# Small parameter loads moved from the Activation queue to the SP queue, with the two pre-norm gain transposes split between start-up and the setup turn

A Trainium2 kernel in raw Bass, reviewed for correctness before it was run.

## The reference

~~~python
import math
import jax, jax.numpy as jnp
from jax import lax
import numpy as np
D_MODEL = 2048
BATCH = 1
SEQ = 256
DEPTH = 1
CHUNK = 64
EPS = 1e-6
GMLP_BLOCK = 128
GMLP_WIDTH = D_MODEL // 2
GMLP_GROUPS = 8
GMLP_GROUP_DIM = GMLP_WIDTH // GMLP_GROUPS
HEAD_DIM = 64
N_Q_HEADS = 16
N_KV_HEADS = 4
GQA_GROUP = N_Q_HEADS // N_KV_HEADS
WINDOW = 128
WINDOW_CHUNKS = WINDOW // CHUNK
Q_WIDTH = N_Q_HEADS * HEAD_DIM
KV_WIDTH = N_KV_HEADS * HEAD_DIM
N_BUCKETS = 32
MAX_DISTANCE = 128
D_FF = 4 * D_MODEL
CONV_WIDTH = 3
OFF_U = 0
OFF_V = OFF_U + GMLP_WIDTH
OFF_Q = OFF_V + GMLP_WIDTH
OFF_K = OFF_Q + Q_WIDTH
OFF_KV = OFF_K + KV_WIDTH
OFF_GA = OFF_KV + KV_WIDTH
OFF_GB = OFF_GA + D_MODEL
IN_COLS = OFF_GB + D_MODEL
kernel_name = "hybrid_gmlp_swa_sink_block"
def rms_norm(x, g):
    xf = x.astype(jnp.float32)
    y = xf * lax.rsqrt(jnp.mean(xf * xf, axis=-1, keepdims=True) + EPS)
    return (y * g.astype(jnp.float32)).astype(x.dtype)
def layer_norm(x, g, b):
    xf = x.astype(jnp.float32)
    mu = jnp.mean(xf, axis=-1, keepdims=True)
    var = jnp.mean(jnp.square(xf - mu), axis=-1, keepdims=True)
    y = (xf - mu) * lax.rsqrt(var + EPS)
    return (y * g.astype(jnp.float32) + b.astype(jnp.float32)).astype(x.dtype)
def t5_bucket(rel):
    nb = N_BUCKETS // 2
    ret = (rel > 0).astype(jnp.int32) * nb
    n = jnp.abs(rel)
    max_exact = nb // 2
    nf = jnp.maximum(n, 1).astype(jnp.float32)
    large = max_exact + (jnp.log(nf / max_exact) / math.log(MAX_DISTANCE / max_exact)
                         * (nb - max_exact)).astype(jnp.int32)
    large = jnp.minimum(large, nb - 1)
    return ret + jnp.where(n < max_exact, n, large)
def gmlp_branch(u, v, ln_v_g, ln_v_b, w_spatial, b_spatial):
    b, s, _ = v.shape
    v = layer_norm(v, ln_v_g, ln_v_b)
    vb = v.reshape(b, s // GMLP_BLOCK, GMLP_BLOCK, GMLP_GROUPS, GMLP_GROUP_DIM)
    pos = jnp.arange(GMLP_BLOCK)
    mask = (pos[None, :] // CHUNK) <= (pos[:, None] // CHUNK)
    ws = jnp.where(mask[None], w_spatial, jnp.zeros((), w_spatial.dtype))
    sp = jnp.einsum('gij,bnjgc->bnigc', ws, vb) + b_spatial.T[None, None, :, :, None]
    return u * sp.reshape(b, s, GMLP_WIDTH)
def swa_branch(q, k, v, rel_bias, sinks):
    b, s, _ = q.shape
    nc = s // CHUNK
    kw = WINDOW_CHUNKS * CHUNK
    qc = q.reshape(b, nc, CHUNK, N_KV_HEADS, GQA_GROUP, HEAD_DIM)
    pad = (WINDOW_CHUNKS - 1) * CHUNK
    def band(t):
        tp = jnp.pad(t, ((0, 0), (pad, 0), (0, 0)))
        tp = tp.reshape(b, nc + WINDOW_CHUNKS - 1, CHUNK, N_KV_HEADS, HEAD_DIM)
        parts = [tp[:, w:w + nc] for w in range(WINDOW_CHUNKS)]
        return jnp.concatenate(parts, axis=2)
    kb, vb = band(k), band(v)
    scores = jnp.einsum('bcqhgd,bckhd->bchgqk', qc, kb).astype(jnp.float32) / math.sqrt(HEAD_DIM)
    qi = jnp.arange(CHUNK)[:, None]
    kj = jnp.arange(kw)[None, :]
    rel = kj - pad - qi
    bias = rel_bias.astype(jnp.float32)[t5_bucket(rel)]
    bias = jnp.transpose(bias, (2, 0, 1)).reshape(N_KV_HEADS, GQA_GROUP, CHUNK, kw)
    scores = scores + bias[None, None]
    key_pos = jnp.arange(nc)[:, None] * CHUNK + jnp.arange(kw)[None, :] - pad
    valid = (key_pos >= 0)[None, :, None, None, None, :]
    scores = jnp.where(valid, scores, jnp.float32(-1e30))
    sink = sinks.astype(jnp.float32).reshape(N_KV_HEADS, GQA_GROUP)[None, None, :, :, None, None]
    m = jnp.maximum(jnp.max(scores, axis=-1, keepdims=True), sink)
    p = jnp.exp(scores - m)
    probs = p / (jnp.sum(p, axis=-1, keepdims=True) + jnp.exp(sink - m))
    out = jnp.einsum('bchgqk,bckhd->bcqhgd', probs.astype(v.dtype), vb)
    return out.reshape(b, s, Q_WIDTH)
def conv_ffn(h, w_up, conv_w, w_down):
    s = h.shape[1]
    up = h @ w_up
    upp = jnp.pad(up, ((0, 0), (CONV_WIDTH - 1, 0), (0, 0)))
    conv = sum(upp[:, i:i + s] * conv_w[i] for i in range(CONV_WIDTH))
    gate, val = conv[..., :D_FF], conv[..., D_FF:]
    return (jax.nn.gelu(gate, approximate=True) * val) @ w_down
def setup_inputs(seed: int = 0) -> dict:
    key = jax.random.key(seed)
    ks = jax.random.split(key, 20)
    f32 = jnp.float32
    nrm = lambda k, shp, sc: jax.random.normal(k, shp, f32) * sc
    return {
        "x": nrm(ks[0], (BATCH, SEQ, D_MODEL), 1.0),
        "ln_pre_mix": 1.0 + nrm(ks[1], (D_MODEL,), 0.05),
        "w_in": nrm(ks[2], (D_MODEL, IN_COLS), D_MODEL ** -0.5),
        "ln_v_g": 1.0 + nrm(ks[3], (GMLP_WIDTH,), 0.05),
        "ln_v_b": nrm(ks[4], (GMLP_WIDTH,), 0.02),
        "w_spatial": nrm(ks[5], (GMLP_GROUPS, GMLP_BLOCK, GMLP_BLOCK), GMLP_BLOCK ** -0.5),
        "b_spatial": 1.0 + nrm(ks[6], (GMLP_GROUPS, GMLP_BLOCK), 0.1),
        "rel_bias": nrm(ks[7], (N_BUCKETS, N_Q_HEADS), 0.2),
        "sinks": nrm(ks[8], (N_Q_HEADS,), 0.5),
        "w_a_out": nrm(ks[9], (GMLP_WIDTH, D_MODEL), GMLP_WIDTH ** -0.5),
        "w_b_out": nrm(ks[10], (Q_WIDTH, D_MODEL), Q_WIDTH ** -0.5),
        "w_o": nrm(ks[11], (D_MODEL, D_MODEL), D_MODEL ** -0.5),
        "ln_post_mix": 1.0 + nrm(ks[12], (D_MODEL,), 0.05),
        "ln_pre_ffn": 1.0 + nrm(ks[13], (D_MODEL,), 0.05),
        "w_up": nrm(ks[14], (D_MODEL, 2 * D_FF), D_MODEL ** -0.5),
        "conv_w": nrm(ks[15], (CONV_WIDTH, 2 * D_FF), CONV_WIDTH ** -0.5),
        "w_down": nrm(ks[16], (D_FF, D_MODEL), D_FF ** -0.5),
        "ln_post_ffn": 1.0 + nrm(ks[17], (D_MODEL,), 0.05),
    }
def reference(x, ln_pre_mix, w_in, ln_v_g, ln_v_b, w_spatial, b_spatial, rel_bias, sinks,
              w_a_out, w_b_out, w_o, ln_post_mix, ln_pre_ffn, w_up, conv_w, w_down,
              ln_post_ffn):
    for _ in range(DEPTH):
        h = rms_norm(x, ln_pre_mix)
        proj = h @ w_in
        z = jax.nn.gelu(proj[..., OFF_U:OFF_Q], approximate=True)
        u, v_sg = z[..., :GMLP_WIDTH], z[..., GMLP_WIDTH:]
        q = proj[..., OFF_Q:OFF_K]
        k = proj[..., OFF_K:OFF_KV]
        v = proj[..., OFF_KV:OFF_GA]
        gate_a = jax.nn.sigmoid(proj[..., OFF_GA:OFF_GB])
        gate_b = jax.nn.sigmoid(proj[..., OFF_GB:])
        y_a = gmlp_branch(u, v_sg, ln_v_g, ln_v_b, w_spatial, b_spatial) @ w_a_out
        y_b = swa_branch(q, k, v, rel_bias, sinks) @ w_b_out
        mix = (gate_a * y_a + gate_b * y_b) @ w_o
        x = x + rms_norm(mix, ln_post_mix)
        h2 = rms_norm(x, ln_pre_ffn)
        x = x + rms_norm(conv_ffn(h2, w_up, conv_w, w_down), ln_post_ffn)
    return x
_drawn_inputs = setup_inputs
def setup_inputs(seed=0):
    import zlib
    import numpy as np
    out = dict(_drawn_inputs(seed))
    spreads = {}
    factors = {'ln_v_b': 5.617, 'sinks': 8.0}
    for name, (base, spread) in spreads.items():
        noise = np.random.default_rng([zlib.crc32(name.encode()), seed]).standard_normal(out[name].shape)
        drawn = base * np.exp(spread * noise) if base else spread * noise
        out[name] = __import__('jax').numpy.asarray(drawn.astype(out[name].dtype))
    for name, factor in factors.items():
        out[name] = (out[name] * factor).astype(out[name].dtype)
    return out
~~~

## The kernel before

This version passed the check below.

Parts that the change does not touch are left out, as marked.

~~~python
import math
from contextlib import ExitStack
import concourse.bass as bass
from concourse import mybir
ALU = mybir.AluOpType
ACT = mybir.ActivationFunctionType
AX = mybir.AxisListType
F32 = mybir.dt.float32
F32R = mybir.dt.float32r
P = 128
S = 256
T = S // P
D = 2048
KD = D // P
GW = 1024
G8 = GW // P
CHUNK = 64
HD = 64
HQ = 16
HKV = 4
REP = HQ // HKV
QW = HQ * HD
KVW = HKV * HD
BUCKETS = 32
FF = 4 * D
EPS = 1e-6
OFF_V = GW
OFF_Q = 2 * GW
OFF_GA = OFF_Q + QW + 2 * KVW
REL = 192
UNIT = 2048
HALF = UNIT // 2
RAW = 4
RING = 4
GC = 256
SW = 1024
N_VSG = 0
N_QKV = N_VSG + KD
N_U = N_QKV + 2 * 2 * (QW + 2 * KVW) // GC
N_GATE = N_U + 2 * 2 * GW // GC
N_Y = N_GATE + 2 * 2 * 2 * D // GC
N_WO = N_Y + 2 * 2 * D // GC
N_UP = N_WO + 2 * KD
N_DOWN = N_UP + 2 * 2 * 2 * FF // GC
N_END = N_DOWN + 2 * FF // P
G_QKV = 0
G_U = G_QKV + (QW + 2 * KVW) // GC
G_GATE = G_U + GW // GC
G_Y = G_GATE + 2 * D // GC
G_UP = G_Y + 2 * D // GC
G_END = G_UP + 2 * FF // GC
XCHUNKS = ((0, 256), (256, 512), (512, 1024), (1024, 2048))
TR_AT = {0: (0, 1), 1: (2, 3), 3: (4, 5), 4: (6, 7), 7: (8, 9), 8: (10, 11), 9: (12, 13), 10: (14, 15)}
def block_program(nc, x, ln_pre_mix, w_in, ln_v_g, ln_v_b, w_spatial, b_spatial, rel_bias, sinks, w_a_out, w_b_out,
                  w_o, ln_post_mix, ln_pre_ffn, w_up, conv_w, w_down, ln_post_ffn, bucket_onehot, out):
    x = x.rearrange("b s d -> (b s) d")
    out = out.rearrange("b s d -> (b s) d")
    bias_rows = nc.dram_tensor("bias_rows", (CHUNK, HQ * REL), F32, kind="Internal").ap()
# ... lines 59 to 61 left out
    with ExitStack() as ctx:
        def sb(name, shape, dt=F32):
            return ctx.enter_context(nc.sbuf_tensor(name, shape, dt))
        def sem(name):
            return ctx.enter_context(nc.semaphore(name))
        raw = sb("raw", [P, RAW, UNIT])
        w_hi = sb("w_hi", [P, RING, HALF], F32R)
        w_lo = sb("w_lo", [P, RING, HALF], F32R)
        actT = sb("actT", [P, KD, 2, S], F32R)
        xs = sb("xs", [P, RING, 2, S], F32R)
        ident = sb("ident", [P, P])
        gvec = sb("gvec", [P, 2, KD])
        convw = sb("convw", [P, 3, 2 * FF // P])
        relb = sb("relb", [BUCKETS, HQ])
        onehot = sb("onehot", [BUCKETS, REL])
        sink_nat = sb("sink_nat", [P, HQ])
        sink = sb("sink", [P, HQ])
        rrow = sb("rrow", [P, S])
        stat = sb("stat", [P, 96])
# ... lines 81 to 97 left out
        bias = region(17792, HQ, 2 * CHUNK)
        bsp = region(19840, G8, P)
        wsT = region(20864, G8, P)
        mask0 = region(21888, P)
# ... lines 102 to 109 left out
        xn = region(9600, T, D)
        gnat = region(14720, 2, P)
        convnat = region(14976, 3, P)
        relperm = region(13696, HQ)
        lnvg = region(15744, GW)
        lnvb = region(16768, GW)
        biasrow = region(9600, REL)
        wsn = region(22144, G8, P)
        spat = region(3328, T, P)
        junk_mix = region(13696, 2 * T, SW)
# ... lines 120 to 134 left out
        ps = ctx.enter_context(nc.psum_tensor("ps", [P, 8, 512], F32))
        raw_landed = [sem(f"raw_landed{i}") for i in range(RAW)]
        x_landed = [sem(f"x_landed{i}") for i in range(len(XCHUNKS))]
        first_half_landed = sem("first_half_landed")
        small = {k: sem(f"{k}_landed") for k in ("relb", "onehot", "gmix", "gffn", "convw", "ws", "sink", "bsp",
                                                 "lnvg", "lnvb", "gain", "gain2")}
        bias_stored = sem("bias_stored")
        bias_landed = [sem(f"bias_landed{i}") for i in range(2)]
# ... lines 143 to 155 left out
        bias_out = sem("bias_out")
        setup_tr = sem("setup_tr")
        setup_cp = sem("setup_cp")
        sq_done = sem("sq_done")
        tot_done = sem("tot_done")
# ... lines 161 to 199 left out
        MIX_IN, LNV, MIX_OUT, FFN_IN, FFN_OUT = 0, 2, 4, 6, 8
        SWEEP_MIX, SWEEP_FFN = 10, 14
        ZSUM, ZNEG = 18, 20
        WARM, WARM_OUT = 28, 29
        ROOT, RECIP = 32, 64
        MAX, TOP, SHIFT, SINKEXP, SUM, DEN, RDEN = range(7)
        ATT = (10, 9)
        SHIFTED = (6, 5)
        XC = 512
        CONV = 6
        YS = 3
# ... lines 211 to 214 left out
        block = ctx.enter_context(nc.Block())
        @block.sync
        def _(sp):
            def load(m, slot, src):
                if not (isinstance(m, int) and m == 0):
                    sp.wait_ge(lo_ready, 8 * m + (2 * slot - 6))
                dst = raw[:, slot, :].rearrange("p (k c) -> p k c", k=src.shape[1])
                sp.dma_start(dst, src).then_inc(raw_landed[slot], 16)
            def load_x(i):
                c0, c1 = XCHUNKS[i]
                sp.dma_start(xn[:, :, c0:c1], x[:, c0:c1].rearrange("(t p) d -> p t d", p=P)).then_inc(x_landed[i], 16)
            def units_a(m, w, c0, c1):
                for s in range(RAW):
                    load(m, s, w[:, s % 2 * 8:s % 2 * 8 + 8, bass.ds((c0, c1)[s // 2], GC)])
            def units_b(m, w, i, c0):
                for s in range(RAW):
                    load(m, s, w[:, bass.ds(8 * i + 2 * s, 2), c0:c0 + SW])
            load_x(0)
            for half, landed in enumerate((first_half_landed, raw_landed[0])):
                sp.dma_start(raw[:, 0, half * HALF:(half + 1) * HALF], w_in[:, half, OFF_V:OFF_V + SW]).then_inc(landed, 16)
            for s, chunk in ((1, 1), (2, 2), (3, 3)):
                if s < 3:
                    load_x(chunk)
                load(0, s, w_in[:, 2 * s:2 * s + 2, OFF_V:OFF_V + SW])
            load_x(3)
            units_b(1, w_in, 1, OFF_V)
            for base, turns, off in ((N_QKV // 8, (QW + 2 * KVW) // (2 * GC), OFF_Q),
                                     (N_U // 8, GW // (2 * GC), 0), (N_GATE // 8, 2 * D // (2 * GC), OFF_GA)):
                with sp.Fori(0, turns) as i:
                    units_a(i + base, w_in, i * (2 * GC) + off, i * (2 * GC) + (off + GC))
            with sp.Fori(0, D // (2 * GC)) as i:
                for s in range(RAW):
                    load(i + N_Y // 8, s, (w_a_out, w_b_out)[s % 2][:, :, bass.ds(i * (2 * GC) + s // 2 * GC, GC)])
            for sweep in range(2):
                for i in range(KD // 8):
                    units_b(N_WO // 8 + sweep * (KD // 8) + i, w_o, i, sweep * SW)
            with sp.Fori(0, FF // GC) as i:
                units_a(i + N_UP // 8, w_up, i * GC, i * GC + FF)
            for sweep in range(2):
                with sp.Fori(0, FF // P // 8) as i:
                    units_b(i + (N_DOWN // 8 + sweep * (FF // P // 8)), w_down, i, sweep * SW)
            pieces = [(0, 0, SW), (0, SW, D), (1, 0, SW), (1, SW, SW + SW // 2), (1, SW + SW // 2, D)]
            for i, (t, c0, c1) in enumerate(pieces):
                sp.wait_ge(fin, i + 1)
                sp.dma_start(out[t * P:(t + 1) * P, c0:c1], x1[:, t, c0:c1]).then_inc(out_stored, 16)
            sp.wait_ge(out_stored, 16 * len(pieces))
        @block.gpsimd
        def _(pool):
            pool.memset(stat[:, WARM:WARM + 1], 1.0).then_inc(warm_set, 1)
            pool.memset(ident[:], 0.0).then_inc(pool_done, 1)
            pool.wait_ge(pool_done, 1)
            pool.affine_select(out=ident[:], in_=ident[:], compare_op=ALU.not_equal, fill=1.0, base=0,
                               pattern=[[-1, P]], channel_multiplier=1).then_inc(ident_ready, 1)
            pool.memset(kT[:, :, 0:CHUNK], 0.0).then_inc(pool_done, 1)
# ... lines 269 to 271 left out
            pool.memset(mask0[0:CHUNK, 0:CHUNK], -1e30).then_inc(pool_done, 1)
            pool.wait_ge(small["ws"], 16)
            pool.memset(wsn[0:CHUNK, :, CHUNK:P], 0.0).then_inc(pool_done, 1)
        @block.scalar
        def _(act):
# ... lines 277 to 285 left out
            def split_xs(m, h, src):
                act.wait_ge(half_used, 8 * m + (h - RING + 1))
                act.activation(xs[:, h % RING, 0, :], src, ACT.Copy)
                split(m, h)
            def copy_out(g, bank, used):
                act.wait_ge(half_used, used)
                if not (isinstance(g, int) and g == 0):
                    act.wait_ge(summed, g)
                act.activation(lo_part, ps[:, bank:bank + 2, S:2 * S], ACT.Copy).then_inc(copied, 1)
            def split_x(k):
                act.wait_ge(tr_done, k + 1)
                act.activation(actT[:, k, 0, :], ps[:, k % 4, 0:S], ACT.Copy, scale=gvec[:, 0, k:k + 1]).then_inc(hi_split, 1)
            def split_rows(which, before, quarter):
                for k in range(4 * quarter, 4 * quarter + 4):
                    act.wait_ge(tr_done, before + k + 1)
                    act.activation(actT[:, k, 0, :], ps[:, 4 + k % 4, 0:S], ACT.Copy, scale=gvec[:, which, k:k + 1])\
                       .then_inc(hi_split, 1)
            def square(src, junk, col, done_sem=None):
                act.activation(junk, src, ACT.Square, accum_out=stat[:, col:col + 1]).then_inc(sq_done, 1)
            def root(col, t, before):
                act.wait_ge(ms_done, before + t + 1)
                act.activation(stat[:, ROOT + col + t:ROOT + col + t + 1], stat[:, col + t:col + t + 1], ACT.Sqrt)\
                   .then_inc(rt_done, 1)
            def load_root_table(i):
                act.activation(stat[:, WARM_OUT + i:WARM_OUT + i + 1], stat[:, WARM:WARM + 1], ACT.Sqrt)
            act.dma_start(gnat[0:KD, 0, :], ln_pre_mix.rearrange("(k p) -> k p", p=P)).then_inc(small["gmix"], 16)
            act.dma_start(gnat[0:KD, 1, :], ln_pre_ffn.rearrange("(k p) -> k p", p=P)).then_inc(small["gffn"], 16)
            act.dma_start(relb[:], rel_bias).then_inc(small["relb"], 16)
            act.dma_start(onehot[:], bucket_onehot).then_inc(small["onehot"], 16)
            act.wait_ge(warm_set, 1)
            load_root_table(0)
            act.wait_ge(setup_cp, 1)
            for k in (0, 1):
                split_x(k)
            for h in (0, 1):
                split(0, h, fresh=True)
            for k in (2, 3):
                split_x(k)
            for h in (2, 3):
                split(0, h, fresh=True)
            act.dma_start(wsn, w_spatial.rearrange("g i j -> i g j")).then_inc(small["ws"], 16)
            act.dma_start(convnat, conv_w.rearrange("i (t p) -> t i p", p=P)).then_inc(small["convw"], 16)
            act.dma_start(sink_nat[:], sinks.partition_broadcast(P)).then_inc(small["sink"], 16)
            act.dma_start(bsp, b_spatial.partition_broadcast(P)).then_inc(small["bsp"], 16)
            act.dma_start(lnvg, ln_v_g.partition_broadcast(P)).then_inc(small["lnvg"], 16)
            act.dma_start(lnvb, ln_v_b.partition_broadcast(P)).then_inc(small["lnvb"], 16)
            for h, k in ((4, 4), (5, None), (6, 6), (7, None)):
                if k is not None:
                    split_x(k)
                    split_x(k + 1)
                split(0, h)
            for h, k in ((0, 8), (1, 10), (2, 12), (3, 14), (4, None), (5, None), (6, None), (7, None)):
                if k is not None:
                    split_x(k)
                    split_x(k + 1)
                split(1, h)
                if h in (3, 4):
                    act.wait_ge(x_landed[len(XCHUNKS) - 1], 16)
                    if h == 4:
                        act.wait_ge(sq_done, 1)
                    square(xn[:, h - 3, :], xs[:].rearrange("p r a s -> p (r a s)"), MIX_IN + h - 3)
                if h == 5:
                    for t in range(T):
                        root(MIX_IN, t, 0)
            for i in range((N_U - N_QKV) // 8):
                m = i + N_QKV // 8
                for h in range(8):
                    split(m, h)
                    if i == 0 and h == 3:
                        for t in range(T):
                            act.wait_ge(rs_done, t + 1)
                            act.wait_ge(half_used, N_QKV)
# ... lines 358 to 396 left out
            ins.then_inc(k_dup, 1)
            act.wait_ge(small["sink"], 16)
            act.activation(sink[:].rearrange("p (k a b) -> p k a b", a=2, b=2),
                           sink_nat[:].rearrange("p (k b a) -> p k a b", a=2, b=2), ACT.Copy).then_inc(sink_ready, 1)
            for h in range(8):
                split(m + 1, h)
# ... lines 403 to 406 left out
            def gate_turn(kv, n, first=False):
# ... lines 408 to 411 left out
                if first:
                    act.wait_ge(v_cp, 2)
                    act.wait_ge(z_step, 4 * T)
                    act.wait_ge(setup_cp, 4)
                else:
                    act.wait_ge(pv_mm, j)
# ... lines 418 to 442 left out
            def y_turn(i, first=False):
                m = i + N_Y // 8
                g = 4 * i + G_Y
                for h in range(8):
# ... lines 447 to 464 left out
                    if h == (4 if first else 3):
                        if first:
                            act.wait_ge(scaled, G_Y)
                        for off in (0, KD):
                            part = gates[:, bass.ds(4 * i + off, 4), :]
                            act.activation(part, part, ACT.Sigmoid).then_inc(sig_done, 1)
# ... lines 471 to 478 left out
            for t in range(T):
                act.dma_start(x2[:, t, :], x[t * P:(t + 1) * P, :]).then_inc(x2_landed[t], 16)
            act.dma_start(gain, ln_post_mix.partition_broadcast(P)).then_inc(small["gain"], 16)
            for sweep in range(2):
                for i in range(2):
# ... lines 484 to 500 left out
            for t in range(T):
# ... lines 502 to 506 left out
                root(MIX_OUT, t, 2 * T)
            split_rows(1, KD, 0)
            split(m, 3)
            for quarter in range(1, 4):
                split_rows(1, KD, quarter)
            def gelu_of(it):
                act.wait_ge(conv_step, 2 * CONV * it + CONV)
# ... lines 514 to 550 left out
            act.wait_ge(ff_done, FF // GC)
            act.dma_start(gain2, ln_post_ffn.partition_broadcast(P)).then_inc(small["gain2"], 16)
            with act.Fori(1, FF // P // 8) as i:
                down_turn(0, i)
# ... lines 555 to 566 left out
        def _(dve):
# ... lines 568 to 581 left out
                dve.tensor_tensor(dst, dst, rrow[:].unsqueeze(1).broadcast_to([P, 2, S]), ALU.mult).then_inc(scaled, 1)
            def mean_square(col, width, t, sem, count):
                dve.wait_ge(sem, count)
                c = stat[:, col + t:col + t + 1]
                dve.tensor_scalar(c, c, 1.0 / width, EPS, ALU.mult, ALU.add).then_inc(ms_done, 1)
            def recip(col, t, before):
                dve.wait_ge(rt_done, before + t + 1)
                dve.reciprocal(stat[:, RECIP + col + t:RECIP + col + t + 1], stat[:, ROOT + col + t:ROOT + col + t + 1])\
                   .then_inc(rs_done, 1)
                dve.wait_ge(rs_done, before + t + 1)
            def split_x(k):
                dve.wait_ge(hi_split, k + 1)
                dve.scalar_tensor_tensor(out=actT[:, k, 1, :], in0=ps[:, k % 4, 0:S], scalar=gvec[:, 0, k:k + 1],
                                         in1=actT[:, k, 0, :].bitcast(F32), op0=ALU.mult,
                                         op1=ALU.subtract).then_inc(lo_split, 1)
            def split_rows(which, before, quarter):
                for k in range(4 * quarter, 4 * quarter + 4):
                    dve.wait_ge(hi_split, before + k + 1)
                    dve.scalar_tensor_tensor(out=actT[:, k, 1, :], in0=ps[:, 4 + k % 4, 0:S],
                                             scalar=gvec[:, which, k:k + 1], in1=actT[:, k, 0, :].bitcast(F32),
                                             op0=ALU.mult, op1=ALU.subtract).then_inc(lo_split, 1)
            def total(col, sweep_col, t, sq_before):
                dve.wait_ge(sq_done, sq_before + T + t + 1)
                dve.tensor_tensor(stat[:, col + t:col + t + 1], stat[:, sweep_col + t:sweep_col + t + 1],
                                  stat[:, sweep_col + T + t:sweep_col + T + t + 1], ALU.add).then_inc(tot_done, 1)
            dve.wait_ge(setup_tr, 1)
            dve.tensor_copy(gvec[:], ps[:, 4, 0:2 * KD].rearrange("p (a k) -> p a k", a=2)).then_inc(setup_cp, 1)
            for k in (0, 1):
                split_x(k)
            for h in (0, 1):
                split(0, h)
            for k in (2, 3):
                split_x(k)
            for h in (2, 3):
                split(0, h)
            for h, k in ((4, 4), (5, None), (6, 6), (7, None)):
                if k is not None:
                    split_x(k)
                    split_x(k + 1)
                split(0, h)
            for h, k in ((0, 8), (1, 10), (2, 12), (3, 14), (4, None), (5, None), (6, None), (7, None)):
                if k is not None:
                    split_x(k)
                    split_x(k + 1)
                split(1, h)
                if h == 4:
                    for t in range(T):
                        mean_square(MIX_IN, D, t, sq_done, t + 1)
                if h == 5:
                    for t in range(T):
                        recip(MIX_IN, t, 0)
                        col = RECIP + MIX_IN + t
                        dve.tensor_copy(rrep[:, t, :], stat[:, col:col + 1].broadcast_to([P, P])).then_inc(rrep_done, 1)
                if h == 6:
                    dve.wait_ge(small["relb"], 16)
                    dve.tensor_copy(relperm[0:BUCKETS].rearrange("p (k a b) -> p k a b", a=2, b=2),
                                    relb[:].rearrange("p (k b a) -> p k a b", a=2, b=2)).then_inc(rb_perm, 1)
            dve.wait_ge(pool_done, 4)
            outs = [qT[:, 2 * g:2 * g + 2, :] for g in range(QW // GC)] + [ksum, vT[:, :, CHUNK:]]
# ... lines 641 to 655 left out
                            mean_square(LNV, GW, t, sq_done, T + t + 1)
                    if i == 1 and h == 6:
                        for t in range(T):
                            recip(LNV, t, T)
                            dve.tensor_scalar(zv[:, t, :], zv[:, t, :], stat[:, ZNEG + t:ZNEG + t + 1],
                                              stat[:, RECIP + LNV + t:RECIP + LNV + t + 1], ALU.add,
                                              ALU.mult).then_inc(z_step, 1)
                    if i > 0 and h == 3:
                        add_scaled(2 * i - 1, 2, outs[2 * i - 1])
                    if i == 1 and h == 3:
                        dve.wait_ge(bias_mm, 1)
                        dve.tensor_copy(biasrow[0:HQ], ps[0:HQ, 4, 0:REL]).then_inc(bias_out, 1)
                    if h == 7:
                        add_scaled(2 * i, 0, outs[2 * i])
            m = N_U // 8
            for h in range(8):
                split(m, h)
                if h == 3:
                    add_scaled(G_U - 1, 2, outs[G_U - 1])
                if h == 4:
                    dve.wait_ge(small["lnvg"], 16)
                    for t in range(T):
                        dve.wait_ge(z_step, T + t + 1)
                        dve.tensor_tensor(zv[:, t, :], zv[:, t, :], lnvg, ALU.mult).then_inc(z_step, 1)
                if h == 5:
                    dve.wait_ge(setup_tr, 2)
                    dve.tensor_copy(convw[:], ps[:, 6, 0:3 * P].rearrange("p (i t) -> p i t", i=3)).then_inc(setup_cp, 1)
                    dve.wait_ge(setup_tr, 3)
                    dve.tensor_copy(wsT[:, 0:4, :], ps[:, 7, :].rearrange("j (g i) -> j g i", i=P)).then_inc(setup_cp, 1)
                if h == 7:
                    add_scaled(G_U, 0, uT[:, 0:2, :])
            for h in range(8):
                split(m + 1, h)
                if h == 0:
                    for c in range(2):
                        dve.wait_ge(v_tr, c + 1)
                        dve.tensor_copy(vband[:, :, c * P:(c + 1) * P],
                                        ps[:, 4 + c, :].rearrange("k (c d) -> k c d", d=P)).then_inc(v_cp, 1)
                if h == 1:
                    dve.wait_ge(setup_tr, 4)
                    dve.tensor_copy(wsT[:, 4:8, :], ps[:, 6, :].rearrange("j (g i) -> j g i", i=P)).then_inc(setup_cp, 1)
                if h == 3:
                    add_scaled(G_U + 1, 2, uT[:, 2:4, :])
                if h == 5:
                    dve.wait_ge(small["lnvb"], 16)
                    for t in range(T):
                        dve.wait_ge(z_step, 2 * T + t + 1)
                        dve.tensor_tensor(zv[:, t, :], zv[:, t, :], lnvb, ALU.add).then_inc(z_step, 1)
                if h == 7:
                    add_scaled(G_U + 2, 0, uT[:, 4:6, :])
            def pv_copy(kv, n):
                dve.wait_ge(pv_mm, 2 * kv + (n + 1))
                dve.tensor_copy(qT[:, bass.ds(2 * kv, 2), n * P:(n + 1) * P],
                                ps[:, 6, 0:2 * P].rearrange("d (a q) -> d a q", a=2)).then_inc(pv_out, 1)
            def gate_turn(kv, n, first=False):
# ... lines 711 to 739 left out
                dve.wait_ge(att, at + 1)
                dve.tensor_tensor(soft[:, TOP, :], soft[:, MAX, :], sink[:, heads], ALU.max).then_inc(att, 1)
                dve.wait_ge(att, at + 2)
                dve.tensor_tensor(sc, sc, spread(TOP), ALU.subtract).then_inc(att, 1)
                dve.tensor_tensor(soft[:, SHIFT, :], sink[:, heads], soft[:, TOP, :], ALU.subtract).then_inc(att, 1)
                split(m, 4)
                split(m, 5)
# ... lines 747 to 757 left out
                if first:
                    dve.wait_ge(small["bsp"], 16)
                    dve.wait_ge(u_gelu, 1)
                dve.wait_ge(spatial, j + 1)
                dve.tensor_tensor(spat, ps[:, 7, 0:S].rearrange("c (t i) -> c t i", t=T),
                                  bsp[:, j, :].unsqueeze(1).broadcast_to([P, T, P]), ALU.add).then_inc(sp_step, 1)
                dve.wait_ge(sp_step, 2 * j + 1)
                dve.tensor_tensor(uT[:, j, :].rearrange("c (t i) -> c t i", t=T),
# ... lines 766 to 771 left out
            def branch(g, bank, c, which, is_out=False):
# ... lines 773 to 778 left out
                else:
                    dve.wait_ge(y_step, done + 1)
                    add_out(g, bank, ysum)
                    dve.wait_ge(summed, g + 1)
                    dve.tensor_tensor(ysum, ysum, gates[:, bass.ds(2 * c + KD, 2), :], ALU.mult).then_inc(y_step, 1)
                    dve.wait_ge(y_step, done + 2)
                    dve.tensor_tensor(gates[:, bass.ds(2 * c, 2), :], ysum, yprod, ALU.add).then_inc(y_step, 1)
            def y_turn(i, first=False):
                m = i + N_Y // 8
                g = 4 * i + G_Y
                for h in range(8):
# ... lines 790 to 800 left out
                    if h == 2 and first:
                        pv_copy(HKV - 1, 1)
                        add_scaled(g - 1, 2, gates[:, 2 * KD - 2:2 * KD, :])
                    if h == 3 and not first:
                        branch(g - 1, 2, 2 * i - 1, 1)
# ... lines 806 to 823 left out
            for sweep in range(2):
                for i in range(2):
                    m = N_WO // 8 + 2 * sweep + i
                    for h in range(8):
# ... lines 828 to 833 left out
                        if sweep == 1 and i == 0 and h == 3:
                            dve.wait_ge(small["gain"], 16)
                            for t in range(T):
                                sweep_out(4, t, x1[:, t, 0:SW], gain[:, 0:SW], 2 * T)
# ... lines 838 to 858 left out
            residual(1)
            split_rows(1, KD, 0)
            split_rows(1, KD, 1)
            sweep_out(0, 1, x1[:, 1, SW:D], gain[:, SW:D], 3 * T)
            residual(2)
            split_rows(1, KD, 2)
            split(m, 3)
            residual(3)
            split_rows(1, KD, 3)
            for half in (gsum, vsum):
                ins = dve.memset(half[:, :, 0:2], 0.0)
            ins.then_inc(halo, 1)
            dve.wait_ge(halo, 1)
            def conv(g, local, it, src, dst, tile0):
# ... lines 873 to 877 left out
                def w(i, a):
                    return convw[:, i, bass.ds(2 * it + (tile0 + a), 1)]
                for a in range(2):
                    dve.tensor_scalar(dst[:, a, :], src[:, a, 2:2 + S], w(2, a), None, ALU.mult).then_inc(conv_step, 1)
# ... lines 882 to 934 left out
            def down_turn(sweep, i, first=False):
                m = i + (N_DOWN // 8 + sweep * (FF // P // 8))
                for h in range(8):
# ... lines 938 to 941 left out
                    if first and sweep == 1 and h == 3:
                        dve.wait_ge(small["gain2"], 16)
                        for t in range(T):
                            sweep_out(4, t, yn[0][:, t, :], gain2[:, 0:SW], 5 * T)
# ... lines 946 to 971 left out
        def _(pe):
# ... lines 973 to 1008 left out
            def half_v(k):
# ... lines 1010 to 1013 left out
                for xpart, wpart in ((x_hi, w_hi), (x_lo, w_hi), (x_hi, w_lo)):
                    if wpart is w_lo:
                        pe.wait_ge(lo_ready, k + 1)
                    for t in range(T):
                        for c in range(2):
                            ins = pe.matmul(ps[:, 4 + 2 * t + c, :], xpart[:, t * P:(t + 1) * P],
                                            wpart[:, slot, c * 512:(c + 1) * 512],
                                            start=(k == 0 and xpart is x_hi and wpart is w_hi),
                                            stop=(k == KD - 1 and wpart is w_lo))
                ins.then_inc(half_used, 1)
            def turn_x(k):
# ... lines 1025 to 1029 left out
                for t in range(T):
                    ins = pe.transpose(ps[:, k % 4, t * P:(t + 1) * P], xn[:, t, k * P:(k + 1) * P], ident[:])
                ins.then_inc(tr_done, 1)
            def bank_free(g):
                if not (isinstance(g, int) and g < 2):
                    pe.wait_ge(summed, g - 1)
            def group_turn(m, g, after=None, rows=None):
                for h in range(8):
                    if rows is not None and h < 4:
                        rows(h)
                    if h % 4 == 0:
                        bank_free(g + h // 4)
                    half_a(m, h, h % 4 * 4, 0, KD - 1, h // 4 * 2)
                    if after and h in after:
                        after[h]()
            def rows(src, before, ready, counts, banks_read=None):
                def ahead(h):
                    for k in range((0, 8, 12, 16)[h], (8, 12, 16, 16)[h]):
                        if k >= 4:
                            pe.wait_ge(lo_split, before + k - 3)
                        for t in range(T):
                            if k % 4 == 0:
                                pe.wait_ge(ready, counts(k // 4, t))
                            ins = pe.transpose(ps[:, 4 + k % 4, t * P:(t + 1) * P], src[:, t, k * P:(k + 1) * P], ident[:])
                        ins.then_inc(tr_done, 1)
                    if h == 0 and banks_read is not None:
                        pe.wait_ge(*banks_read)
                    pe.wait_ge(lo_split, before + 4 * h + 4)
                return ahead
            def keep_clock(count):
                for _ in range(count):
                    pe.matmul(ps[:, 7, 0:P], ident[:], ident[:], start=True, stop=True)
            pe.wait_ge(ident_ready, 1)
            pe.wait_ge(small["gmix"], 16)
            pe.wait_ge(small["gffn"], 16)
            for a in range(2):
                ins = pe.transpose(ps[:, 4, a * KD:(a + 1) * KD], gnat[0:KD, a, :], ident[0:KD, 0:KD])
            ins.then_inc(setup_tr, 1)
            def spread_rrow(bank, times):
                for t in range(T):
                    pe.wait_ge(rrep_done, T * (times - 1) + t + 1)
                    ins = pe.transpose(ps[:, bank, t * P:(t + 1) * P], rrep[:, t, :], ident[:])
                ins.then_inc(rrow_tr, 1)
            for k in range(KD):
                for ahead in TR_AT.get(k, ()):
                    turn_x(ahead)
                if k == 0:
                    keep_clock(8)
                half_v(k)
            spread_rrow(3, 1)
            def bias_table():
                pe.wait_ge(z_gelu, T)
                pe.wait_ge(rb_perm, 1)
                pe.wait_ge(small["onehot"], 16)
                pe.matmul(ps[0:HQ, 4, 0:REL], relperm[0:BUCKETS], onehot[:], start=True, stop=True).then_inc(bias_mm, 1)
            group_turn(N_QKV // 8, 0, {3: lambda: pe.wait_ge(rrow_done, 1), 6: bias_table})
            with pe.Fori(1, (N_U - N_QKV) // 8) as i:
                group_turn(i + N_QKV // 8, 2 * i)
            def turn_setup():
                pe.wait_ge(bias_out, 1)
                pe.wait_ge(small["convw"], 16)
                for i in range(3):
                    ins = pe.transpose(ps[:, 6, i * P:(i + 1) * P], convnat[:, i, :], ident[:])
                ins.then_inc(setup_tr, 1)
                pe.wait_ge(pool_done, 6)
                for g in range(4):
                    ins = pe.transpose(ps[:, 7, g * P:(g + 1) * P], wsn[:, g, :], ident[:])
                ins.then_inc(setup_tr, 1)
            def turn_values():
                pe.wait_ge(scaled, G_U)
                for c in range(2):
                    for q in range(S // CHUNK):
                        ins = pe.transpose(ps[:, 4 + c, q * P:(q + 1) * P], vT[:, c, q * CHUNK:q * CHUNK + P], ident[:])
                    ins.then_inc(v_tr, 1)
                pe.wait_ge(setup_cp, 2)
                for g in range(4):
                    ins = pe.transpose(ps[:, 6, g * P:(g + 1) * P], wsn[:, 4 + g, :], ident[:])
                ins.then_inc(setup_tr, 1)
            group_turn(N_U // 8, G_U, {2: turn_setup, 7: turn_values})
            group_turn(N_U // 8 + 1, G_U + 2)
            pe.wait_ge(setup_cp, 4)
            def gate_turn(kv, n, first=False):
                j = 2 * kv + n
                def scores():
                    if not first:
                        pe.wait_ge(sp_step, 2 * j)
                    pe.wait_ge(staged, j + 1)
                    for t in range(T):
                        ins = pe.matmul(ps[:, 7, t * P:(t + 1) * P], z_st[:, t, :], w_st, start=True, stop=True)
                    ins.then_inc(spatial, 1)
# ... lines 1120 to 1128 left out
                def turn_probs():
                    pe.wait_ge(att, att_base(kv, n) + ATT[n])
                    for g in range(REP):
                        ins = pe.transpose(ps[:, 5, g * P:(g + 1) * P], sc[:, g, :], ident[:])
                    ins.then_inc(p_tr, 1)
                def values():
# ... lines 1135 to 1165 left out
            for sweep in range(2):
# ... lines 1167 to 1171 left out
                b_turn(m + 1, bank, range(8), last=True)
            keep_clock(15)
            group_turn(N_UP // 8, G_UP, {3: lambda: pe.wait_ge(sw_out, 2 * T),
                                         6: lambda: spread_rrow(4, 2)},
                       rows(x1, KD, x1_done, lambda quarter, t: T * quarter + t + 1, (sw_out, T + 1)))
            with pe.Fori(1, FF // GC) as it:
                group_turn(it + N_UP // 8, 2 * it + G_UP)
# ... lines 1179 to 1188 left out
_INS = ["x", "ln_pre_mix", "w_in", "ln_v_g", "ln_v_b", "w_spatial", "b_spatial", "rel_bias", "sinks", "w_a_out",
        "w_b_out", "w_o", "ln_post_mix", "ln_pre_ffn", "w_up", "conv_w", "w_down", "ln_post_ffn"]
_OUTS = [((1, S, D), "float32")]
def bucket_onehot():
    import numpy as np
    rel = np.arange(REL) - (2 * CHUNK - 1)
# ... lines 1195 to 1200 left out
def kernel(**inputs):
# ... lines 1202 to 1207 left out
    for name in _INS + ["bucket_onehot"]:
        a = bucket_onehot() if name == "bucket_onehot" else _np.ascontiguousarray(inputs[name])
        arrays[f"in_{name}_dram"] = a
        args.append(nc.dram_tensor(f"in_{name}_dram", a.shape, _mybir.dt.from_np(a.dtype), kind="ExternalInput").ap())
    for i, (shape, dtype) in enumerate(_OUTS):
        dt = _mybir.dt.from_np(_np.dtype(dtype))
        args.append(nc.dram_tensor(f"out_{i}_dram", shape, dt, kind="ExternalOutput").ap())
# ... lines 1215 to 1219 left out
~~~

## The change

The change takes nine small parameter loads off the Activation engine's instruction stream and issues them from SP, behind the first two units of weight loads, so start-up is left to `x`, the first weights and `ln_pre_mix`. Only the first gain vector is transposed at start. The FFN gain is transposed later in `turn_setup`, into spare columns of the bank that already carries the conv weights, and copied into `gvec[:, 1, :]` next to `convw`. The eight clock-warming matmuls move ahead of the wait for the first gain, so that PE is busy while that load is in flight.

~~~diff
--- before.py
+++ after.py
@@ -237,8 +237,17 @@
                     load_x(chunk)
                 load(0, s, w_in[:, 2 * s:2 * s + 2, OFF_V:OFF_V + SW])
             load_x(3)
             units_b(1, w_in, 1, OFF_V)
+            sp.dma_start(relb[:], rel_bias).then_inc(small["relb"], 16)
+            sp.dma_start(onehot[:], bucket_onehot).then_inc(small["onehot"], 16)
+            sp.dma_start(gnat[0:KD, 1, :], ln_pre_ffn.rearrange("(k p) -> k p", p=P)).then_inc(small["gffn"], 16)
+            sp.dma_start(sink_nat[:], sinks.partition_broadcast(P)).then_inc(small["sink"], 16)
+            sp.dma_start(wsn, w_spatial.rearrange("g i j -> i g j")).then_inc(small["ws"], 16)
+            sp.dma_start(convnat, conv_w.rearrange("i (t p) -> t i p", p=P)).then_inc(small["convw"], 16)
+            sp.dma_start(lnvg, ln_v_g.partition_broadcast(P)).then_inc(small["lnvg"], 16)
+            sp.dma_start(lnvb, ln_v_b.partition_broadcast(P)).then_inc(small["lnvb"], 16)
+            sp.dma_start(bsp, b_spatial.partition_broadcast(P)).then_inc(small["bsp"], 16)
             for base, turns, off in ((N_QKV // 8, (QW + 2 * KVW) // (2 * GC), OFF_Q),
                                      (N_U // 8, GW // (2 * GC), 0), (N_GATE // 8, 2 * D // (2 * GC), OFF_GA)):
                 with sp.Fori(0, turns) as i:
                     units_a(i + base, w_in, i * (2 * GC) + off, i * (2 * GC) + (off + GC))
@@ -308,11 +317,8 @@
                    .then_inc(rt_done, 1)
             def load_root_table(i):
                 act.activation(stat[:, WARM_OUT + i:WARM_OUT + i + 1], stat[:, WARM:WARM + 1], ACT.Sqrt)
             act.dma_start(gnat[0:KD, 0, :], ln_pre_mix.rearrange("(k p) -> k p", p=P)).then_inc(small["gmix"], 16)
-            act.dma_start(gnat[0:KD, 1, :], ln_pre_ffn.rearrange("(k p) -> k p", p=P)).then_inc(small["gffn"], 16)
-            act.dma_start(relb[:], rel_bias).then_inc(small["relb"], 16)
-            act.dma_start(onehot[:], bucket_onehot).then_inc(small["onehot"], 16)
             act.wait_ge(warm_set, 1)
             load_root_table(0)
             act.wait_ge(setup_cp, 1)
             for k in (0, 1):
@@ -322,14 +328,8 @@
             for k in (2, 3):
                 split_x(k)
             for h in (2, 3):
                 split(0, h, fresh=True)
-            act.dma_start(wsn, w_spatial.rearrange("g i j -> i g j")).then_inc(small["ws"], 16)
-            act.dma_start(convnat, conv_w.rearrange("i (t p) -> t i p", p=P)).then_inc(small["convw"], 16)
-            act.dma_start(sink_nat[:], sinks.partition_broadcast(P)).then_inc(small["sink"], 16)
-            act.dma_start(bsp, b_spatial.partition_broadcast(P)).then_inc(small["bsp"], 16)
-            act.dma_start(lnvg, ln_v_g.partition_broadcast(P)).then_inc(small["lnvg"], 16)
-            act.dma_start(lnvb, ln_v_b.partition_broadcast(P)).then_inc(small["lnvb"], 16)
             for h, k in ((4, 4), (5, None), (6, 6), (7, None)):
                 if k is not None:
                     split_x(k)
                     split_x(k + 1)
@@ -604,9 +604,9 @@
                 dve.wait_ge(sq_done, sq_before + T + t + 1)
                 dve.tensor_tensor(stat[:, col + t:col + t + 1], stat[:, sweep_col + t:sweep_col + t + 1],
                                   stat[:, sweep_col + T + t:sweep_col + T + t + 1], ALU.add).then_inc(tot_done, 1)
             dve.wait_ge(setup_tr, 1)
-            dve.tensor_copy(gvec[:], ps[:, 4, 0:2 * KD].rearrange("p (a k) -> p a k", a=2)).then_inc(setup_cp, 1)
+            dve.tensor_copy(gvec[:, 0, :], ps[:, 4, 0:KD]).then_inc(setup_cp, 1)
             for k in (0, 1):
                 split_x(k)
             for h in (0, 1):
                 split(0, h)
@@ -678,8 +678,9 @@
                         dve.wait_ge(z_step, T + t + 1)
                         dve.tensor_tensor(zv[:, t, :], zv[:, t, :], lnvg, ALU.mult).then_inc(z_step, 1)
                 if h == 5:
                     dve.wait_ge(setup_tr, 2)
+                    dve.tensor_copy(gvec[:, 1, :], ps[:, 6, 3 * P:3 * P + KD])
                     dve.tensor_copy(convw[:], ps[:, 6, 0:3 * P].rearrange("p (i t) -> p i t", i=3)).then_inc(setup_cp, 1)
                     dve.wait_ge(setup_tr, 3)
                     dve.tensor_copy(wsT[:, 0:4, :], ps[:, 7, :].rearrange("j (g i) -> j g i", i=P)).then_inc(setup_cp, 1)
                 if h == 7:
@@ -1059,23 +1060,19 @@
             def keep_clock(count):
                 for _ in range(count):
                     pe.matmul(ps[:, 7, 0:P], ident[:], ident[:], start=True, stop=True)
             pe.wait_ge(ident_ready, 1)
+            keep_clock(8)
             pe.wait_ge(small["gmix"], 16)
-            pe.wait_ge(small["gffn"], 16)
-            for a in range(2):
-                ins = pe.transpose(ps[:, 4, a * KD:(a + 1) * KD], gnat[0:KD, a, :], ident[0:KD, 0:KD])
-            ins.then_inc(setup_tr, 1)
+            pe.transpose(ps[:, 4, 0:KD], gnat[0:KD, 0, :], ident[0:KD, 0:KD]).then_inc(setup_tr, 1)
             def spread_rrow(bank, times):
                 for t in range(T):
                     pe.wait_ge(rrep_done, T * (times - 1) + t + 1)
                     ins = pe.transpose(ps[:, bank, t * P:(t + 1) * P], rrep[:, t, :], ident[:])
                 ins.then_inc(rrow_tr, 1)
             for k in range(KD):
                 for ahead in TR_AT.get(k, ()):
                     turn_x(ahead)
-                if k == 0:
-                    keep_clock(8)
                 half_v(k)
             spread_rrow(3, 1)
             def bias_table():
                 pe.wait_ge(z_gelu, T)
@@ -1088,10 +1085,11 @@
             def turn_setup():
                 pe.wait_ge(bias_out, 1)
                 pe.wait_ge(small["convw"], 16)
                 for i in range(3):
-                    ins = pe.transpose(ps[:, 6, i * P:(i + 1) * P], convnat[:, i, :], ident[:])
-                ins.then_inc(setup_tr, 1)
+                    pe.transpose(ps[:, 6, i * P:(i + 1) * P], convnat[:, i, :], ident[:])
+                pe.wait_ge(small["gffn"], 16)
+                pe.transpose(ps[:, 6, 3 * P:3 * P + KD], gnat[0:KD, 1, :], ident[0:KD, 0:KD]).then_inc(setup_tr, 1)
                 pe.wait_ge(pool_done, 6)
                 for g in range(4):
                     ins = pe.transpose(ps[:, 7, g * P:(g + 1) * P], wsn[:, g, :], ident[:])
                 ins.then_inc(setup_tr, 1)
~~~

## The check

The check is the build for the chip, then a run in the instruction-level simulator with its race detector on. The run must end, and the outputs must be finite and agree with the reference within bounds. The ways it can end:

A. it passes
B. a data race: two accesses to the same memory (SBUF, PSUM or DRAM) that nothing orders, a PSUM bank conflict among them
C. a semaphore race: a wait that different increments can meet, or an increment or clear that is not ordered with a wait and can change what the wait sees
D. deadlock or hang: instructions wait on each other for ever, whether the build finds the cycle, the simulator stops, or the run times out
E. NaN or inf turns up in an output or on the way
F. wrong values: finite, but they differ from the reference by more than the check allows
G. a read of memory that was never written or still holds another tile's data, or an access out of bounds
H. the build refuses the kernel: no space, an operand or instruction that the hardware rules do not allow, or a check of the builder such as low-precision accumulation
I. the chip stops the program with an error

## The review, before the run

**Deadlock through the new SP position.** The small loads follow `units_b(1, w_in, 1, OFF_V)`. Its last load waits for `lo_ready >= 8*1 + (2*3 - 6) = 8`, which means `split(0, 0..7)` has finished. Nothing visible on that path needs a moved load: PE now waits only for `ident_ready` and `gmix`, and `gmix` is still issued by ACT. On DVE the first consumer is the `small["relb"]` wait at `h == 6` of unit group 1, after `lo_ready` has reached 8. Pool's `small["ws"]` wait comes after its earlier memsets. PE's `pool_done >= 6` is much later. No cycle.

**Semaphore counts.** `setup_tr` still has four increments: first gain, conv plus FFN gain, `wsn` groups 0-3, `wsn` groups 4-7. `setup_cp` also keeps four: `gvec[:, 0, :]`, `convw` and the two halves of `wsT`. The new `gvec[:, 1, :]` copy adds none, so every existing threshold keeps its meaning. Each entry of `small` still receives exactly one DMA of 16.

**The copy without an increment.** `dve.tensor_copy(gvec[:, 1, :], ps[:, 6, 3 * P:3 * P + KD])` is followed on DVE by the `convw` copy, which raises `setup_cp` to 2. The file already signals a run of DVE writes through the last one, in the `gsum`/`vsum` memsets with `halo`. ACT's first read of `gvec[:, 1, k]` is in `split_rows(1, KD, ...)`. Long before that, ACT executes `act.wait_ge(setup_cp, 4)` in the first gate turn. DVE's own read follows `hi_split` increments that ACT makes after that wait, so it is ordered too.

**PSUM bank 6.** The conv transposes fill columns 0-383 and the gain fills 384-399, within 512. The transposes do not accumulate, so clearing written-bits between them loses no data. DVE waits for `setup_tr >= 2`, now attached to the last of the four transposes. PE next writes bank 6 in `turn_values` after `pe.wait_ge(setup_cp, 2)`, which follows both DVE reads. Meanwhile PE writes bank 7 and banks 0-3, so there is no bank conflict.

**PSUM banks 4 and 7 at start.** The single transpose goes to bank 4. The `setup_cp` to ACT split chain still precedes the split operands that `half_v(0)` consumes. `keep_clock` writes bank 7 earlier, still after `ident_ready`, and `half_v(0)` restarts that bank with `start=True` from the same engine.

**Longer life of `gnat`.** This deserves the least trust. `gnat` occupies columns 14720-14975 of the shared region, and its second row of data is now live until `turn_setup`. Previously it was dead after the first transpose.
- Visible neighbours are disjoint: `xn` ends at 13696, `relperm` ends at 13712, `convnat` starts at 14976 and `lnvg` at 15744.
- `junk_mix` (13696-17791) belongs to the later `w_o` sweeps.
- Persistent buffers appear to end at 9600. The 8192-column `gates` would fit exactly between 9600 and `bias` at 17792. DVE first writes `gates` after it has waited for `setup_tr >= 2`.
- A hidden alias, such as `rrep` or the LayerNorm square scratch, would break this. `convnat`, in the same area, already had to survive the same interval.

**Late loads into other buffers.** `wsn`, `convnat`, `lnvg`, `lnvb`, `bsp` and `sink_nat` keep their destinations and consumer waits. Arriving later creates no visible earlier user to overwrite.

**Shapes and initialisation.** `gnat[0:KD, 1, :]` is [16, 128] and transposes to [128, 16], matching `gvec[:, 1, :]`. Only `gvec[:, 0, :]` is read before the setup turn. `turn_setup` assigns `ins` again before using it. All loads are plain copies without a cast, which the Trainium skill's DMA page allows from SP as from ACT.

**Numerics.** Values and rounding are unchanged.

Chances: A 90%, B 4%, C 1%, D 2%, E 0.5%, F 1%, G 0.5%, H 0.5%, I 0.5%.
Forecast: A.

## The result

The version passed the check. It also gave the right result on a Trainium2 chip.

## Which parts matter

Each of these was run through the same check:

- the change without its part at lines 241 to 241 (from `for base, turns, off in ((N_QKV // 8, (QW + 2 * KVW) // (2 * GC), OFF_`) of the kernel before: deadlocked ("DeadlockException: Deadlock detected! / simulate(): machine quiescent with 44 timeline(s) still parked — deadlock: /   core 0 I-1993: parked on SemWait { wait: SyncWait { sync_type: semaphore, id: 109, ant_name: Some("relb_landed"), wait_mode: sem_ge_imm, wait_value: Some(16), wait_reg: None }, receive_overhead_ns: 7 }")
- the change without its part at lines 312 to 314 (from `act.dma_start(gnat[0:KD, 1, :], ln_pre_ffn.rearrange("(k p) -> k p", p`) of the kernel before: failed with a data race ("RaceCondition: Single-core race (core 0) / WRITE(relb) without proper synchronization with prior op WRITE(relb) that updates relb_landed to 16, but this WRITE only waited on relb_landed >= 0. Both are SDMA packets (numbered per (queue, engine) ring, over the whole run, in the order their producers registered them): prior is packets on HWDGE queue of Activation (qActDynamicHW) engines 0,1,2,3,4,5,6,7,8,9,10,11,12,13,14,15 (#2 on engine 0); current is packets on HWDGE queue of SP (qSPDynamicHW) engines 0,1,2,3,4,5,6,7,8,9,10,11,12,13,14,15 (#13 on engine 0")
- the change without its part at lines 326 to 608 (from `act.dma_start(wsn, w_spatial.rearrange("g i j -> i g j")).then_inc(sma`) of the kernel before: read memory that it had not written, or went out of bounds ("RuntimeError: Attempt to read data for psum tensor ps (id: 1) accessed memory that's partially uninitialized")

## Why

**One load per destination, from one queue.** Each of the nine moved loads must leave ACT and appear on SP, exactly once. Two part-out runs show this for `relb`.
- Without the SP loads, the simulated run deadlocked with a waiter parked on `relb_landed` at 16. In code order, the only visible wait on it is DVE's `dve.wait_ge(small["relb"], 16)` at `h == 6` of the second unit. With ACT's copies gone, no instruction raises that semaphore.
- Without the removal of the three ACT loads that follow `gmix`, `relb` was written from both queues. The detector reported a WRITE that "only waited on relb_landed >= 0".

**Place in SP's stream.** The loads follow `units_b(1, w_in, 1, OFF_V)`, whose last load waits for `lo_ready >= 8 + (2*3 - 6) = 8`. PE now waits only for `ident_ready` and `small["gmix"]` at start, and ACT still issues `gmix`. So that threshold needs none of the moved loads.

A slip would have been to put them after the first `sp.Fori`. That loop starts at `N_QKV // 8 = 2`, and its first trip's slot 3 waits for 8*2 + 0 = 16. If `lo_ready` rises by one per DVE `split`, as its use in `half_v` suggests, DVE stops at the `relb` wait after `split(1, 6)` with a count of 15. SP and DVE would then wait for each other (not run).

**The first gain.** PE transposes only `gnat[0:KD, 0, :]` into `ps[:, 4, 0:KD]`, and DVE's copy narrows to the same 16 columns. The third part-out run restored the wide copy of `0:2*KD`, together with ACT's other six loads. It stopped on a read of partially uninitialized `ps`. The tool names no instruction, but the wide copy reads columns 16 to 31 of bank 4, which nothing has written by then.

**The second gain in bank 6.**
- The conv transposes fill columns 0-383 and the gain fills 384-399, inside the bank's 512.
- Earlier, `half_v` accumulated into this bank. PE waits for `z_gelu` in `bias_table` before it comes to `turn_setup`.
- `setup_tr` is now raised by the gain transpose, the last of the four. The Trainium skill's TensorE page says matmuls complete in program order, so DVE's `dve.wait_ge(setup_tr, 2)` covers all four. Had the increment stayed on the third conv transpose, DVE could have read the gain columns too early (not run).
- The `gvec[:, 1, :]` copy stands before the `convw` copy, which raises `setup_cp` to 2. `turn_values` waits for that value before it writes all 512 columns of bank 6. With the two copies swapped, that wait would no longer have covered the gain's read; whether a wait inside `half_a`, whose body is left out, would have covered it is not shown (not run).

**Counts.** `setup_tr` and `setup_cp` each keep four increments, so no threshold moves. ACT waits for `setup_cp >= 4` in the first gate turn, well before `split_rows(1, KD, ...)` reads the second gain. DVE's reads there follow `hi_split`.

**Longer life of `gnat`.** Row 1 now stays live until `turn_setup`. The visible neighbours are disjoint: `relperm` ends at 13712 and `convnat` begins at 14976. Some region definitions are left out, so the passing run, rather than the text, closes this point.

**Warm-up matmuls.** `keep_clock(8)` reads only `ident`, after `ident_ready`. It writes bank 7, which `half_v(0)` later restarts with `start=True` on the same engine.

**Not settled.** No run left out the PE edits or the `gvec[:, 1, :]` copy alone. Nothing shown measures whether start-up became faster.

## On a chip

A simulator pass alone leaves open real DMA arrival times: the Trainium skill's DMA page says completion is not in order per issuing engine, and in the code each moved load has its own semaphore. Here the result states that the version also gave the right output on a Trainium2 chip, though one good run does not cover every timing.

## The review in hindsight

The forecast was right. Two steps decided it: working out the last `units_b` wait as 8 and finding no moved load on that path, and checking that "Each entry of `small` still receives exactly one DMA of 16". The first two part-out runs fail on exactly that count: none issued, then two.

The review also placed the new copy ahead of the `setup_cp` increment that releases bank 6, which is why that wait covers the copy without an increment of its own.

One gap: for bank 6 it named the next writer but not the earlier user of columns 384-399. `half_v` had used them, and the visible `pe.wait_ge(z_gelu, T)` in `bias_table` comes before the new transpose on PE. Its doubt about the longer life of `gnat` was fair and turned out harmless.

## What to carry to other kernels

When loads move between queues, count the increments each semaphore gets: the runs above show that a load issued nowhere deadlocks its first waiter, and one issued from both queues with no wait between the two is a write race. Narrow the consumer together with the producer: with the old wide copy restored, the run stopped on partly unwritten PSUM. Then work out the new queue's own waits ahead of the moved loads and compare them with what the first consumer needs.
